# A change to a kernel

A Trainium2 kernel in Tile. Each change is traced through the code before it is run; then its result is given, and at the end why.

## The inputs

From the reference program:

~~~python
D_MODEL = 2048
BATCH = 1
SEQ = 256
DEPTH = 1
HEAD_DIM = 128
N_HEADS = 4
BRANCH_WIDTH = N_HEADS * HEAD_DIM
N_BRANCHES = 4
DIFF_DIM = HEAD_DIM // 2
IDX_HEADS = 16
IDX_DIM = 64
TOPK_MAX = 256
DILATED_CONFIGS = ((128, 1), (512, 4), (2048, 16))
N_BUCKETS = 32
MAX_DISTANCE = 2048
BLOCK_Q = 128
RMS_EPS = 1e-6
N_BIAS_HEADS = 3 * N_HEADS
QKV_COLS = 3 * BRANCH_WIDTH
IN_SIZES = (N_BRANCHES * BRANCH_WIDTH, N_BRANCHES * D_MODEL, QKV_COLS, IDX_HEADS * IDX_DIM,
            IDX_DIM, IDX_HEADS, QKV_COLS, N_HEADS, QKV_COLS, QKV_COLS)
IN_OFFSETS = tuple(int(o) for o in np.cumsum(IN_SIZES)[:-1])
N_IN = int(sum(IN_SIZES))
kernel_name = 'hybrid_dsa_fox_diff_dilated_gated'
_drawn_inputs = setup_inputs
def setup_inputs(seed: int = 0) -> dict:
    key = jax.random.key(seed)
    ks = jax.random.split(key, 13)
    def nrm(k, shape, scale):
        return scale * jax.random.normal(k, shape, jnp.float32)
    return {
        'x': nrm(ks[0], (BATCH, SEQ, D_MODEL), 1.0),
        'norm_w': 1.0 + nrm(ks[1], (DEPTH, D_MODEL), 0.05),
        'w_in': nrm(ks[2], (DEPTH, D_MODEL, N_IN), D_MODEL ** -0.5),
        'fox_b_f': 4.0 + nrm(ks[3], (DEPTH, N_HEADS), 1.0),
        'diff_lq1': nrm(ks[4], (DEPTH, DIFF_DIM), 0.1),
        'diff_lk1': nrm(ks[5], (DEPTH, DIFF_DIM), 0.1),
        'diff_lq2': nrm(ks[6], (DEPTH, DIFF_DIM), 0.1),
        'diff_lk2': nrm(ks[7], (DEPTH, DIFF_DIM), 0.1),
        'diff_subln_w': 1.0 + nrm(ks[8], (DEPTH, HEAD_DIM), 0.05),
        'w_branch': nrm(ks[9], (DEPTH, N_BRANCHES, BRANCH_WIDTH, D_MODEL), BRANCH_WIDTH ** -0.5),
        'w_out': nrm(ks[10], (DEPTH, D_MODEL, D_MODEL), D_MODEL ** -0.5),
        'rel_bias': nrm(ks[11], (N_BUCKETS, N_BIAS_HEADS), 0.5),
        'final_norm_w': 1.0 + nrm(ks[12], (D_MODEL,), 0.05),
    }
def setup_inputs(seed=0):
    import zlib
    import numpy as np
    out = dict(_drawn_inputs(seed))
    spreads = {}
    factors = {'diff_lk1': 7.163, 'diff_lq2': 7.573, 'diff_lk2': 2.886, 'diff_subln_w': 4.313}
    for name, (base, spread) in spreads.items():
        noise = np.random.default_rng([zlib.crc32(name.encode()), seed]).standard_normal(out[name].shape)
        drawn = base * np.exp(spread * noise) if base else spread * noise
        out[name] = jnp.asarray(drawn.astype(out[name].dtype))
    for name, factor in factors.items():
        out[name] = (out[name] * factor).astype(out[name].dtype)
    return out
~~~

## The kernel

This version passes the check below. Parts that the changes do not touch are left out, as marked.

~~~python
# ... lines 1 to 4 stand in the diff
import concourse.tile as tile
from concourse import mybir
from concourse.masks import make_identity
from concourse._compat import with_exitstack
F32 = mybir.dt.float32
F32R = mybir.dt.float32r
AF = mybir.ActivationFunctionType
ALU = mybir.AluOpType
P = 128
S = 256
D = 2048
KC = D // P
# ... lines 17 to 21 left out
NEG = -1.0e30
FILL = -1.0e37
# ... lines 24 to 31 stand in the diff
SIZES = (2048, 8192, 1536, 1024, 64, 16, 1536, 4, 1536, 1536)
OFFS = [0]
for _s in SIZES:
    OFFS.append(OFFS[-1] + _s)
(O_Z, O_G, O_DSA, O_IQ, O_IK, O_IW, O_FOX, O_FF, O_DIFF, O_DIL) = OFFS[:10]
NBUCKETS = 32
VLEN = 383
# ... lines 39 to 42 left out
def shape_constants():
    oh = np.zeros((NBUCKETS + 2, VLEN), np.float32)
    for i in range(VLEN):
# ... lines 46 to 50 left out
        mult = int(d <= 128) + int(d % 4 == 0) + int(d % 16 == 0)
        oh[NBUCKETS + 1, i] = math.log(mult) if mult else NEG
    co = np.zeros((NBUCKETS + 2, 13), np.float32)
    co[NBUCKETS, 0:8] = 1.0
# ... lines 55 to 65 stand in the diff
    nc = tc.nc
    x = x[0]
    w_in = w_in[0]
    w_out = w_out[0]
    w_branch = w_branch[0]
    out = out[0]
# ... lines 72 to 101 stand in the diff
                hi = wp.tile([P, 2048], F32R, name="whi", tag="whi", bufs=SPLIT + 1)
                lo = wp.tile([P, 2048], F32R, name="wlo", tag="wlo", bufs=SPLIT + 1)
            n_ = u.nk * u.n
# ... lines 105 to 116 stand in the diff
    ones = const.tile([P, P], F32, name="ones")
    nc.vector.memset(ones, 1.0)
    ident = const.tile([P, P], F32, name="ident")
    make_identity(nc, ident)
    mhalf = const.tile([P, 4], F32, name="mhalf")
# ... lines 122 to 125 left out
    def row_bcast(name, src, n):
        t_ = const.tile([P, n], F32, name=name)
        nc.gpsimd.dma_start(t_, bass.AP(tensor=src.tensor, offset=src.offset, ap=[[0, P], [1, n]]))
        return t_
    oh_sb = at.tile([34, VLEN], F32, name="oh_sb", tag="rel", bufs=2)
    nc.gpsimd.dma_start(oh_sb, oh)
    co_sb = const.tile([34, 13], F32, name="co_sb")
# ... lines 133 to 139 stand in the diff
    sub_sb = const.tile([P, 1], F32, name="sub_sb")
    nc.gpsimd.dma_start(sub_sb, subln_w.rearrange("o p -> p o"))
    hT = big.tile([P, KC, 2, S], F32R, name="hT", tag="r1")
    xs = big.tile([P, 2, D], F32, name="xs", tag="m")
    nwT = const.tile([P, 16], F32, name="nwT")
# ... lines 145 to 147 left out
    def prep_x(i):
        tps = {}
        for c in (2 * i, 2 * i + 1):
            tps[c] = att_ps("tp")
            for t in range(2):
                nc.tensor.transpose(tps[c][:, t * P:(t + 1) * P], xs[:, t, c * P:(c + 1) * P], ident)
        for c, tp in tps.items():
            src = tp[:, :S]
            nc.scalar.activation(hT[:, c, 0], src, AF.Copy, scale=nwT[:, c:c + 1])
            nc.vector.scalar_tensor_tensor(hT[:, c, 1], src, nwT[:, c:c + 1],
                                           hT[:, c, 0].bitcast(F32),
                                           op0=ALU.mult, op1=ALU.subtract)
# ... lines 160 to 165 stand in the diff
            junk = at.tile([P, D], F32, name="junk", tag="qk")
            nc.scalar.activation(junk, xs[:, t], AF.Square, accum_out=ssq[:, t:t + 1])
            yield
# ... lines 169 to 175 stand in the diff
        yield
        yield
# ... lines 178 to 203 stand in the diff
            nc.vector.scalar_tensor_tensor(lj, lam_in[:, 2 * i], 1.0, lam_in[:, 2 * i + 1],
                                           op0=ALU.mult, op1=ALU.mult, accum_out=lsum[:, i:i + 1])
        yield
        nc.scalar.activation(lsum, lsum, AF.Exp)
        nc.vector.tensor_sub(nlam, lsum[:, 1:2], lsum[:, 0:1])
# ... lines 209 to 236 stand in the diff
                         start=k0 + k == 0, stop=False)
# ... lines 238 to 244 stand in the diff
            def mm(u, part=None, between=None, k0=k0):
                if k0 == 0 and not part:
                    st["ps"] = [ps_of(name) for _ in range(4)]
                ps = st["ps"]
                if part is None:
                    for j in range(4):
                        for k in range(4):
                            T_hi(ps[j], u, k0, j, k)
                            T_lo(ps[j], u, k0, j, k)
                else:
                    for f in (T_hi, T_lo):
                        for k in (2 * part, 2 * part + 1):
                            for j in range(4):
                                f(ps[j], u, k0, j, k)
# ... lines 259 to 270 stand in the diff
        else:
# ... lines 272 to 314 stand in the diff
            T_hi(u.ps, u, 0, 0, k, m=84)
            T_lo(u.ps, u, 0, 0, k, m=84)
    def misc_thread():
        nc.vector.tensor_tensor(kiT, msT[0:64], rrow[0:64], op=ALU.mult)
        for half in (slice(0, 64), slice(64, 128)):
# ... lines 320 to 336 left out
        nc.scalar.activation(fe, fe, AF.Ln, bias=1.0)
# ... lines 338 to 348 left out
        nc.vector.tensor_scalar(ncum, cps[:4, :S], -1.0, None, op0=ALU.mult)
        nc.vector.tensor_copy(cumc.rearrange("p t h -> p (t h)"), cps[:, 256:264])
# ... lines 351 to 370 stand in the diff
        for j in range(4):
            add_halves(qf[:, j], ps[j])
        active.append(("", stack_thread(qf, i)))
    def stack_thread(qf, i):
        for e in range(2):
            yield
            st = V["qi"][i, e] = big.tile([P, 4, S], F32R, name="qi", tag="g", bufs=4)
# ... lines 378 to 380 left out
    selb = [at.tile([P, S], F32, name=f"sc{t}") for t in range(2)]
    def index_thread(t):
        yield
        n = (t + 1) * P
        sc = selb[t]
# ... lines 386 to 410 left out
        for r in range(TOPK // 8):
            nc.vector.max(out=m8, in_=sc[:, :n])
            nc.vector.match_replace(out=sc[:, :n], in_to_replace=m8, in_values=sc[:, :n],
                                    imm_value=MARK)
            if r % 2:
# ... lines 416 to 422 stand in the diff
            nc.tensor.matmul(ps[:, SL[t]], qk[lo_p:hi_p, h, t * P:(t + 1) * P],
                             qk[lo_p:hi_p, 4 + h, :(t + 1) * P], start=True, stop=True)
    def softmax(ps, bias_of):
        lg = at.tile([P, 384], F32, name="lg", tag="lg", bufs=3)
        mx = at.tile([P, 2], F32, name="mx", tag="mx", bufs=6)
        sm = at.tile([P, 2], F32, name="sm", tag="sm", bufs=6)
        for t in range(2):
            b1, b2 = bias_of(t)
            src = ps[:, SL[t]]
            if b2 is not None:
                nc.vector.tensor_tensor(lg[:, SL[t]], src, b2, op=ALU.add)
                src = lg[:, SL[t]]
            nc.vector.tensor_tensor_reduce(out=lg[:, SL[t]], in0=src, in1=b1, scale=1.0,
                                           scalar=MARK, op0=ALU.add, op1=ALU.max,
                                           accum_out=mx[:, t:t + 1])
        nc.vector.tensor_scalar(mx, mx, -1.0, None, op0=ALU.mult)
        for t in range(2):
            nc.scalar.activation(lg[:, SL[t]], lg[:, SL[t]], AF.Exp, bias=mx[:, t:t + 1],
                                 accum_out=sm[:, t:t + 1])
        return lg, sm
    def transposed(pr):
        tp = att_ps("ptp")
# ... lines 445 to 447 left out
        pt = at.tile([P, 384], F32, name="pt", tag="pt", bufs=2)
        nc.scalar.activation(pt, tp[:, :384], AF.Copy)
        return pt
    def scaled(e, r):
        for t in range(2):
# ... lines 453 to 459 stand in the diff
            nc.vector.scalar_tensor_tensor(y, o, scale, V["sz"][:, h], op0=ALU.mult, op1=ALU.mult)
        yield
        nc.scalar.activation(yT[:, h, 0], y, AF.Copy)
        nc.vector.tensor_tensor(yT[:, h, 1], y, yT[:, h, 0].bitcast(F32), op=ALU.subtract)
    def head_thread(b, h):
        if h == 0:
            V["yT"] = big.tile([P, 4, 2, S], F32R, name="yT", tag="y")
        for _ in range(2 * h):
            yield
# ... lines 469 to 479 stand in the diff
        yield
        pt = transposed(e)
        yield
        o = att_ps("o")
        vs = slice(h * P, (h + 1) * P)
# ... lines 485 to 488 left out
    def diff_thread(b, h):
        if h == 0:
            V["yT"] = big.tile([P, 4, 2, S], F32R, name="yT", tag="y")
        for _ in range(2 * h):
            yield
        er = []
# ... lines 495 to 501 stand in the diff
        nc.vector.reciprocal(r1, r1)
        nc.vector.tensor_scalar(r1, r1, nlam, None, op0=ALU.mult)
# ... lines 504 to 510 left out
        yield
        o = att_ps("od")
        vs = slice(h * P, (h + 1) * P)
        v = V["v"]
# ... lines 515 to 521 stand in the diff
                                 accum_out=ms[:, t:t + 1])
        nc.gpsimd.tensor_scalar(ms, ms, 1.0 / P, EPS, op0=ALU.mult, op1=ALU.add)
        nc.gpsimd.tensor_tensor(ms, ms, mhalf[:, :2], op=ALU.pow)
        yield
        for t in range(2):
            nc.vector.tensor_scalar(on[:, t * P:(t + 1) * P], o[:, t * P:(t + 1) * P],
                                    ms[:, t:t + 1], 1.0 - LAMBDA_INIT,
                                    op0=ALU.mult, op1=ALU.mult)
        yield
        yield
        ot = att_ps("otd")
        for t in range(2):
# ... lines 534 to 546 stand in the diff
            V["mT"] = big.tile([P, KC, 2, S], F32R, name="mT", tag="r1")
        mT = V["mT"]
        m = V["m"]
        for i2 in range(2):
            tp = att_ps("mtp2")
            for i in range(2):
                for t in range(2):
                    nc.tensor.transpose(tp[:, i * S + t * P:i * S + (t + 1) * P],
                                        m[:, n, t, (2 * i2 + i) * P:(2 * i2 + i + 1) * P], ident)
            c = 4 * n + 2 * i2
            src = tp.rearrange("p (i s) -> p i s", i=2)
# ... lines 558 to 563 stand in the diff
                V["m"] = big.tile([P, 4, 2, 512], F32, name="m", tag="m")
            m, g = V["m"], V["g"][n]
            for t in range(2):
                if b == 0:
# ... lines 568 to 575 stand in the diff
        actx.close()
        mg = ctx.enter_context(tc.tile_pool(name="mg", bufs=1))
        V["mg"] = mg
        xf = V["xf"] = mg.tile([P, 2, D], F32, name="xf")
# ... lines 580 to 582 left out
        nc.gpsimd.dma_start(fw, bass.AP(tensor=final_w.tensor, offset=final_w.offset,
                                        ap=[[0, P], [1, D]]))
        V["fs"] = mg.tile([P, 2, 5], F32, name="fs")
    def out_col(ps, t, c0, n, i, scale=True):
        xf, fw, fs = V["xf"], V["fw"], V["fs"]
        sl = slice(c0, c0 + n)
        nc.vector.tensor_tensor(xf[:, t, sl], ps, xf[:, t, sl], op=ALU.add)
        sq = V["mg"].tile([P, 512], F32, name="sq", tag="sq", bufs=2)
        nc.scalar.activation(sq[:, :n], xf[:, t, sl], AF.Square, accum_out=fs[:, t, i:i + 1])
        if scale:
            nc.gpsimd.tensor_tensor(xf[:, t, sl], xf[:, t, sl], fw[:, sl], op=ALU.mult)
    def partial(t):
        part = V["mg"].tile([P, 1], F32, name="part", tag="part", bufs=2)
# ... lines 596 to 598 left out
    def final(t, n, part):
        xf, fs, fw = V["xf"], V["fs"], V["fw"]
        rs = V["mg"].tile([P, 1], F32, name="rs", tag="rs", bufs=2)
# ... lines 602 to 605 left out
        for i in range(4):
            sl = slice(cuts[i], cuts[i + 1])
            if i == 3:
# ... lines 609 to 611 left out
                end = slice(D - n, D)
                nc.vector.scalar_tensor_tensor(xf[:, t, end], xf[:, t, end], rs, fw[:, end],
                                               op0=ALU.mult, op1=ALU.mult)
            elif i == 1:
                nc.scalar.activation(xf[:, t, sl], xf[:, t, sl], AF.Copy, scale=rs)
            else:
                nc.vector.tensor_scalar(xf[:, t, sl], xf[:, t, sl], rs, None, op0=ALU.mult)
# ... lines 619 to 630 stand in the diff
                V["ps"] = [main_ps("ps_o") for _ in range(3)]
            st.append(u)
            tok_mm(V["ps"][0], u, m_act, u.k0, KC, 0)
            if len(st) == 4:
                part = partial(0)
                out_col(V["ps"][0], 0, 1536, 512, 3, scale=False)
                final(0, 512, part)
                for i in range(2):
                    for v_ in st:
                        tok_mm(V["ps"][1 + i][:, :S], v_, m_act, v_.k0, KC, 1,
                               slice(i * S, (i + 1) * S))
                    if i == 1:
# ... lines 643 to 684 stand in the diff
    nc.vector.tensor_copy(nwT, nwp[:, :16])
    prep_x(0)
    split(units[0], parts=4, part=0)
    split(units[0], parts=4, part=1)
# ... lines 689 to 698 left out
    for p_ in range(2 * RAMP):
        i = p_ // 2
        if 0 < p_ < 7:
            prep_x(p_ + 1)
        q_ = p_ + 1
        def ahead():
            if q_ == 1:
# ... lines 706 to 716 stand in the diff
            ahead()
            units[i].mm(units[i], part=p_ % 2)
        if p_ % 2:
            for f in units[i].post:
                f()
            run_threads()
            for f in units[i].start:
# ... lines 724 to 741 stand in the diff
        for f in u.post:
# ... lines 743 to 750 left out
_INS = ['x', 'norm_w', 'w_in', 'fox_b_f', 'diff_lq1', 'diff_lk1', 'diff_lq2', 'diff_lk2',
        'diff_subln_w', 'w_branch', 'w_out', 'rel_bias', 'final_norm_w']
# ... lines 753 to 759 stand in the diff
    for name, a in given:
        a = np.ascontiguousarray(a)
        arrays[f"in_{name}_dram"] = a
        args.append(nc.dram_tensor(f"in_{name}_dram", a.shape, mybir.dt.from_np(a.dtype),
                                   kind="ExternalInput").ap())
    args.append(nc.dram_tensor("out_0_dram", (1, S, D), F32, kind="ExternalOutput").ap())
# ... lines 766 to 769 left out
~~~

## The check

Each version is built for the chip and then run in the instruction-level simulator with its race detector on. The run must end, and the outputs must be finite and agree with the reference within bounds. A version can fail by a data race, a semaphore race, a deadlock, NaN or inf, wrong values, a read of memory that it has not written, or a refusal by the build. The simulator fills memory that was never written with NaN and refuses most reads of bytes that still belong to an earlier tile. Tile gives a tile its slot at its first write; tiles of one tag take their slots in the order in which the code first writes them, while other ready work may be reordered; a deadlock over slots is found when the kernel is built. The race detector takes semaphore waits and drains, with what follows from them, as order. Queue order serves between TensorE's matmuls and transposes, except in the row-tile case below; on another engine it does not order a compute instruction's write after an earlier compute instruction's read, whatever the distance. It also counts as data races, when nothing orders them, two engines on one PSUM bank and 32-partition quadrant, reads included; two matmuls from different row tiles of one tiling mode into one bank and quadrant; and two Pool instructions in which different Q7 cores both read or both write the same 16 partitions, the cores being counted from each operand's start partition. A wait on an engine's compute instruction covers its earlier compute instructions. Most reads of SBUF or PSUM bytes last written under another tensor's name are refused, padding included.

## Change 1, to the kernel above

~~~diff
--- before.py
+++ after.py
@@ -1,4 +1,5 @@
 import math
+from collections import deque
 from contextlib import ExitStack
 import numpy as np
 import concourse.bass as bass
@@ -24,8 +25,8 @@
 MARK = -3.0e38
 TOPK = 64
 HSCALE = P ** -0.5
-RAW_BUFS = 4
 SPLIT = 2
+SLOTS = 5
 WARM = 6
 WARM2 = 4
 RAMP = 6
@@ -55,11 +56,17 @@
     co[NBUCKETS, 12] = 1.0
     co[NBUCKETS + 1, 8:12] = 1.0
     return oh, co
+class Raw:
+    def __init__(self, slot, src, k0, nk, c0, n):
+        self.slot, self.src, self.k0, self.nk, self.c0, self.n = slot, src, k0, nk, c0, n
+        self.tile = None
 class Unit:
-    def __init__(self, src, k0, nk, c0, n, mm, post=(), need=(), start=()):
-        self.src, self.k0, self.nk, self.c0, self.n = src, k0, nk, c0, n
+    def __init__(self, raw, mm, post=(), need=(), start=(), pre=(), frees=None, loads=None):
+        self.raw, self.k0, self.nk, self.n = raw, raw.k0, raw.nk, raw.n
         self.mm, self.post = mm, list(post)
-        self.need, self.start = list(need), list(start)
+        self.need, self.start, self.pre = list(need), list(start), list(pre)
+        self.frees = [raw] if frees is None else list(frees)
+        self.loads = [raw] if loads is None else list(loads)
 @with_exitstack
 def body(ctx: ExitStack, tc, x, norm_w, w_in, fox_b_f, lq1, lk1, lq2, lk2, subln_w,
          w_branch, w_out, rel_bias, final_w, oh, co, out):
@@ -72,30 +79,47 @@
     const = ctx.enter_context(tc.tile_pool(name="const", bufs=1))
     big = ctx.enter_context(tc.tile_pool(name="big", bufs=1))
     wp = ctx.enter_context(tc.tile_pool(name="wp", bufs=3))
-    pm = ctx.enter_context(tc.tile_pool(name="pm", bufs=4, space=bass.MemoryType.PSUM))
+    pm = ctx.enter_context(tc.tile_pool(name="pm", bufs=1, space=bass.MemoryType.PSUM))
     pa = ctx.enter_context(tc.tile_pool(name="pa", bufs=4, space=bass.MemoryType.PSUM))
     dram = ctx.enter_context(tc.tile_pool(name="dram", bufs=1, space=bass.MemoryType.DRAM))
     actx = ExitStack()
     at = actx.enter_context(tc.tile_pool(name="at", bufs=1))
     ctx.enter_context(tc.manual_schedule())
+    banks = deque(range(4))
+    bank_of = {}
     def main_ps(name):
-        return pm.tile([P, 512], F32, name=name, tag="pm")
+        i = banks.popleft()
+        ps = pm.tile([P, 512], F32, name=name, tag=f"pm{i}")
+        bank_of[id(ps)] = (i, ps)
+        return ps
+    def done(*tiles):
+        for ps in tiles:
+            if id(ps) in bank_of:
+                banks.append(bank_of.pop(id(ps))[0])
     def att_ps(name):
         return pa.tile([P, 512], F32, name=name, tag="pa")
-    def load(u, parts=1, part=None):
+    waiting = [deque() for _ in range(SLOTS)]
+    def load(r, parts=1, part=None):
         if not part:
-            u.raw = wp.tile([P, 2048], F32, name="raw", tag="raw", bufs=RAW_BUFS)
-        step = u.nk // parts
-        for i in range(0, u.nk, step) if part is None else (part * step,):
-            dst = u.raw[:, i * u.n:(i + step) * u.n].rearrange("p (k n) -> p k n", k=step)
-            rows = slice((u.k0 + i) * P, (u.k0 + i + step) * P)
-            pieces = u.c0 if isinstance(u.c0, tuple) else ((u.c0, u.n),)
+            r.tile = wp.tile([P, 2048], F32, name="raw", tag=f"raw{r.slot}", bufs=1)
+        step = r.nk // parts
+        for i in range(0, r.nk, step) if part is None else (part * step,):
+            dst = r.tile[:, i * r.n:(i + step) * r.n].rearrange("p (k n) -> p k n", k=step)
+            rows = slice((r.k0 + i) * P, (r.k0 + i + step) * P)
+            pieces = r.c0 if isinstance(r.c0, tuple) else ((r.c0, r.n),)
             o = 0
             for c, n in pieces:
                 with nc.allow_non_contiguous_dma(reason="a few narrow columns"):
                     nc.sync.dma_start(dst[:, :, o:o + n],
-                                      u.src[rows, c:c + n].rearrange("(k p) n -> p k n", p=P))
+                                      r.src[rows, c:c + n].rearrange("(k p) n -> p k n", p=P))
                 o += n
+    def free(raws):
+        for r in raws:
+            if waiting[r.slot]:
+                load(waiting[r.slot].popleft())
+    def sums(u):
+        for to, of in u.pre:
+            nc.vector.tensor_tensor(to.tile, to.tile, of.tile, op=ALU.add)
     def split(u, hi=None, lo=None, parts=1, part=None):
         if not part:
             if hi is None:
@@ -105,12 +129,14 @@
             u.hi = hi[:, :n_].rearrange("p (k n) -> p k n", k=u.nk)
             u.lo = lo[:, :n_].rearrange("p (k n) -> p k n", k=u.nk)
         step = u.nk // parts
-        raw = u.raw[:, :u.nk * u.n].rearrange("p (k n) -> p k n", k=u.nk)
+        raw = u.raw.tile[:, :u.nk * u.n].rearrange("p (k n) -> p k n", k=u.nk)
         for i in range(0, u.nk, step) if part is None else (part * step,):
             s_ = slice(i, i + step)
             nc.scalar.activation(u.hi[:, s_], raw[:, s_], AF.Copy)
             nc.vector.tensor_tensor(u.lo[:, s_], raw[:, s_], u.hi[:, s_].bitcast(F32),
                                     op=ALU.subtract)
+        if part is None or part == parts - 1:
+            free(u.frees)
     nw = const.tile([16, P], F32, name="nw")
     nc.scalar.dma_start(nw, norm_w.rearrange("o (c p) -> (o c) p", p=P))
     nc.scalar.preload_act_table_set("sigmoid_and_others")
@@ -133,7 +159,7 @@
     nc.gpsimd.dma_start(co_sb, co)
     nc.gpsimd.dma_start(co_sb[0:32, 0:12], rel_bias)
     bf_sb = row_bcast("bf_sb", fox_b_f, 4)
-    lam_in = at.tile([P, 4, 64], F32, name="lam_in", tag="t256", bufs=5)
+    lam_in = at.tile([P, 4, 64], F32, name="lam_in", tag="t256", bufs=4)
     for i, s_ in enumerate((lq1, lk1, lq2, lk2)):
         nc.gpsimd.dma_start(lam_in[:, i], bass.AP(tensor=s_.tensor, offset=s_.offset,
                                                   ap=[[0, P], [1, 64]]))
@@ -160,6 +186,7 @@
     ssq = const.tile([P, 2], F32, name="ssq")
     rst = const.tile([P, 2], F32, name="rst")
     rst8 = const.tile([P, 2], F32, name="rst8")
+    rsth = const.tile([P, 2], F32, name="rsth")
     rrow = const.tile([P, S], F32, name="rrow")
     def rms_thread():
         for t in range(2):
@@ -169,7 +196,8 @@
         nc.vector.tensor_scalar(ssq, ssq, 1.0 / D, EPS, op0=ALU.mult, op1=ALU.add)
         nc.gpsimd.tensor_tensor(rst, ssq, mhalf[:, 0:2], op=ALU.pow)
         nc.gpsimd.tensor_scalar(rst8, rst, 0.125, None, op0=ALU.mult)
-        dg = at.tile([P, S], F32, name="dg", tag="t256", bufs=5)
+        nc.gpsimd.tensor_scalar(rsth, rst, HSCALE, None, op0=ALU.mult)
+        dg = at.tile([P, S], F32, name="dg", tag="t256", bufs=4)
         for t in range(2):
             nc.gpsimd.tensor_scalar(dg[:, t * P:(t + 1) * P], ident, rst[:, t:t + 1], None,
                                     op0=ALU.mult)
@@ -178,26 +206,27 @@
         rp = att_ps("rp")
         nc.tensor.matmul(rp[:, :S], ones, dg, start=True, stop=True)
         nc.vector.tensor_copy(rrow, rp[:, :S])
-    def rows4():
-        return rrow[:, None, :].to_broadcast([P, 4, S])
-    bias = at.tile([P, 13, S], F32, name="bias")
     nlam = const.tile([P, 1], F32, name="nlam")
+    mask = at.tile([P, S], F32, name="mask")
+    vdr = dram.tile([13, VLEN], F32, name="vdr")
+    V = {}
+    def toeplitz(dst, h, n):
+        nc.gpsimd.dma_start(dst, bass.AP(tensor=vdr.tensor, offset=vdr.offset + h * VLEN,
+                                         ap=[[1, P], [VLEN, n], [1, S]]))
+    def new_bias(h=None):
+        V["bias"] = at.tile([P, 4, S], F32, name="bias", tag="bias", bufs=1)
+        if h is not None:
+            toeplitz(V["bias"], h, 4)
     def const_thread():
         vps = att_ps("vps")
         nc.tensor.matmul(vps[:13, :VLEN], co_sb, oh_sb, start=True, stop=True)
         vsb = at.tile([13, VLEN], F32, name="vsb", tag="rel", bufs=2)
         nc.vector.tensor_copy(vsb, vps[:13, :VLEN])
         yield
-        vdr = dram.tile([13, VLEN], F32, name="vdr")
         nc.gpsimd.dma_start(vdr, vsb)
         yield
-        bt = big.tile([P, 13, S], F32, name="bt", tag="m")
-        nc.gpsimd.dma_start(bt, bass.AP(tensor=vdr.tensor, offset=vdr.offset,
-                                        ap=[[1, P], [VLEN, 13], [1, S]]))
-        for h0 in range(0, 13, 4):
-            yield
-            h1 = min(h0 + 4, 13)
-            nc.gpsimd.tensor_copy(bias[:, h0:h1], bt[:, h0:h1, ::-1])
+        new_bias(0)
+        toeplitz(mask[:, None, :], 12, 1)
         lj = const.tile([P, 64], F32, name="lj")
         lsum = const.tile([P, 2], F32, name="lsum")
         for i in range(2):
@@ -209,28 +238,31 @@
         nc.vector.tensor_scalar(nlam, nlam, LAMBDA_INIT, None, op0=ALU.subtract)
     def h_act(k):
         return hT[:, k, 0], hT[:, k, 1]
-    def tok_units(src, c0, act, nk, evict, name, n=512, need=(), start=()):
+    def tok_units(src, c0, act, slots, evict, name, need=(), start=()):
         st = {}
         units = []
-        for k0 in range(0, nk, 4):
-            def mm(u, k0=k0):
+        nk = 4 * len(slots)
+        for i, slot in enumerate(slots):
+            def mm(u, k0=4 * i):
                 if k0 == 0:
                     st["ps"] = [main_ps(name) for _ in range(2)]
                 for t in range(2):
-                    tok_mm(st["ps"][t][:, :n], u, act, k0, nk, t)
-            units.append(Unit(src, k0, 4, c0, n, mm))
+                    tok_mm(st["ps"][t], u, act, k0, nk, t)
+            units.append(Unit(Raw(slot, src, 4 * i, 4, c0, 512), mm))
         units[0].need += need
-        units[-1].post.append(lambda: evict(st["ps"]))
+        units[-1].post += [lambda: evict(st["ps"]), lambda: done(*st["ps"])]
         units[-1].start += start
         return units
     def tok_mm(ps, u, act, k0, nk, t, cols=slice(None)):
         ts_ = slice(t * P, (t + 1) * P)
         for k in range(u.nk):
             ahi, alo = act(k0 + k)
-            first, last = k0 + k == 0, k0 + k == nk - 1
-            nc.tensor.matmul(ps, ahi[:, ts_], u.hi[:, k, cols], start=first, stop=False)
-            nc.tensor.matmul(ps, ahi[:, ts_], u.lo[:, k, cols], start=False, stop=False)
-            nc.tensor.matmul(ps, alo[:, ts_], u.hi[:, k, cols], start=False, stop=last)
+            three(ps, (ahi[:, ts_], alo[:, ts_]), u, k, k0 + k == 0, k0 + k == nk - 1, cols)
+    def three(ps, act, u, k, first, last, cols=slice(None), on=False):
+        ahi, alo = act
+        nc.tensor.matmul(ps, ahi, u.hi[:, k, cols], start=first, stop=False, skip_group_check=on)
+        nc.tensor.matmul(ps, alo, u.hi[:, k, cols], start=False, stop=False, skip_group_check=on)
+        nc.tensor.matmul(ps, ahi, u.lo[:, k, cols], start=False, stop=last, skip_group_check=on)
     def T_hi(ps, u, k0, j, k, m=P):
         nc.tensor.matmul(ps[:m], u.hi[:, k, j * P:j * P + m],
                          hT[:, k0 + k].rearrange("p a s -> p (a s)"),
@@ -238,7 +270,7 @@
     def T_lo(ps, u, k0, j, k, m=P):
         nc.tensor.matmul(ps[:m, :S], u.lo[:, k, j * P:j * P + m], hT[:, k0 + k, 0],
                          start=False, stop=k0 + k == KC - 1)
-    def T_units(c0, evict, name, start=(), ps_of=main_ps):
+    def T_units(c0, evict, name, slots, ps_of=main_ps):
         st = {}
         units = []
         for k0 in range(0, KC, 4):
@@ -259,12 +291,11 @@
                             if between is not None:
                                 between()
                                 between = None
-            units.append(Unit(w_in, k0, 4, c0, 512, mm))
-        units[-1].post.append(lambda: evict(st["ps"]))
-        units[-1].start += start
+            units.append(Unit(Raw(slots[k0 // 4], w_in, k0, 4, c0, 512), mm))
+        units[-1].post += [lambda: evict(st["ps"]), lambda: done(*st["ps"])]
         return units
     def add_halves(dst, ps, scale=None, m=P):
-        tmp = at.tile([P, S], F32, name="halves", tag="t256", bufs=5)
+        tmp = at.tile([P, S], F32, name="halves", tag="t256", bufs=4)
         if scale is None:
             nc.scalar.activation(tmp[:m], ps[:m, S:], AF.Copy)
             nc.vector.tensor_tensor(dst, ps[:m, :S], tmp[:m], op=ALU.add)
@@ -272,43 +303,169 @@
             nc.scalar.activation(tmp[:m], ps[:m, S:], AF.Copy, scale=scale)
             nc.vector.scalar_tensor_tensor(dst, ps[:m, :S], scale, tmp[:m],
                                            op0=ALU.mult, op1=ALU.add)
-    V = {}
+    def act_forms(T, pool, tag):
+        V["sf"] = big.tile([P, 2, 8, 2, P], F32R, name="sf", tag="sf")
+        a = pool.tile([P, 2, 8, P], F32, name="asum", tag=tag)
+        for t in range(2):
+            c = T[:, 0:8, :, t * P:(t + 1) * P].bitcast(F32)
+            nc.vector.tensor_tensor(a[:, t], c[:, :, 0], c[:, :, 1], op=ALU.add)
+        yield
+        a11, a12, a21, a22 = a[:, 0, 0:4], a[:, 0, 4:8], a[:, 1, 0:4], a[:, 1, 4:8]
+        nc.vector.tensor_tensor(a22, a21, a22, op=ALU.subtract)
+        nc.vector.tensor_tensor(a21, a11, a21, op=ALU.subtract)
+        nc.vector.tensor_tensor(a11, a22, a11, op=ALU.subtract)
+        nc.vector.tensor_tensor(a12, a11, a12, op=ALU.add)
+        yield
+        for t in range(2):
+            nc.scalar.activation(V["sf"][:, t, :, 0], a[:, t], AF.Copy)
+            nc.vector.tensor_tensor(V["sf"][:, t, :, 1], a[:, t],
+                                    V["sf"][:, t, :, 0].bitcast(F32), op=ALU.subtract)
+    def seven(src, c1, c2, base, ev, name, need=(), start=()):
+        st = {}
+        B11, B12 = Raw(0, src, 0, 4, c1, 512), Raw(1, src, 0, 4, c2, 512)
+        B21, B22 = Raw(3, src, 4, 4, c1, 512), Raw(2, src, 4, 4, c2, 512)
+        def whole(half, k0):
+            t = slice(half * P, (half + 1) * P)
+            return lambda k: (base()[:, k0 + k, 0, t], base()[:, k0 + k, 1, t])
+        def form(half, k0):
+            return lambda k: (V["sf"][:, half, k0 + k, 0], V["sf"][:, half, k0 + k, 1])
+        def product(bank, act, first=False):
+            def mm(u):
+                if first:
+                    st[bank] = main_ps(name)
+                for k in range(4):
+                    three(st[bank], act(k), u, k, first and k == 0, k == 3, on=True)
+            return mm
+        def plain(k0, two):
+            def mm(u):
+                for t, bank in enumerate(two):
+                    new = bank not in st
+                    if new:
+                        st[bank] = main_ps(name)
+                    act = whole(t, k0)
+                    for k in range(4):
+                        three(st[bank], act(k), u, k, new and k == 0, k == 3, on=True)
+            return mm
+        def c(k0, c0, two):
+            return Unit(Raw(4, src, k0, 4, c0, 512), plain(k0, two))
+        def read(f, bank, last=False):
+            def g():
+                f(st[bank])
+                if last:
+                    done(st[bank])
+            return g
+        u1 = Unit(B11, product("Y", whole(0, 0), True), loads=[B11, B12, B22, B21], frees=[],
+                  post=[read(ev.p1, "Y")], need=need)
+        u5 = Unit(B11, product("W", form(1, 4), True), loads=[], frees=[], pre=[(B11, B12)],
+                  post=[read(ev.p5, "W")])
+        c2a = c(8, c2, "ZW")
+        u3 = Unit(B22, product("Z", form(0, 4)), loads=[], frees=[], pre=[(B12, B22)])
+        u6 = Unit(B22, product("Y", form(0, 0)), loads=[], frees=[B11], pre=[(B22, B11)],
+                  post=[read(ev.u2, "Y")])
+        c2b = c(12, c2, "ZW")
+        c2b.post += [read(ev.c12, "Z", True)]
+        u7 = Unit(B12, product("Y", form(1, 0)), loads=[], post=[read(ev.u3, "Y")])
+        u2 = Unit(B21, product("X", whole(0, 4), True), loads=[], frees=[],
+                  post=[read(ev.c22, "W", True)])
+        c1a = c(8, c1, "XY")
+        u4 = Unit(B21, product("Y", whole(1, 4)), loads=[], frees=[B22, B21], pre=[(B21, B22)])
+        c1b = c(12, c1, "XY")
+        c1b.post += [read(ev.c11, "X", True), read(ev.c21, "Y", True), ev.end]
+        c1b.start += start
+        return [u1, u5, c2a, u3, u6, c2b, u7, u2, c1a, u4, c1b]
+    class Tok:
+        def __init__(self, dst, s1, s2, end):
+            self.dst, self.s1, self.s2, self.end = dst, s1, s2, end
+        def p1(self, ps):
+            self.d1, self.d2 = self.dst()
+            nc.scalar.activation(self.d1[:, 0], ps, AF.Copy, scale=self.s1[:, 0:1])
+        def p5(self, ps):
+            nc.scalar.activation(self.d2[:, 0], ps, AF.Copy, scale=self.s2[:, 0:1])
+        def u2(self, ps):
+            d = self.d2[:, 0]
+            nc.vector.scalar_tensor_tensor(d, ps, self.s2[:, 0:1], d, op0=ALU.mult,
+                                           op1=ALU.subtract)
+        def u3(self, ps):
+            nc.scalar.activation(self.d2[:, 1], ps, AF.Copy, scale=self.s2[:, 1:2])
+        def c12(self, ps):
+            d = self.d2[:, 0]
+            nc.vector.scalar_tensor_tensor(d, ps, self.s2[:, 0:1], d, op0=ALU.mult,
+                                           op1=ALU.subtract)
+        def c22(self, ps):
+            d = self.d2[:, 1]
+            nc.vector.scalar_tensor_tensor(d, ps, self.s2[:, 1:2], d, op0=ALU.mult,
+                                           op1=ALU.subtract)
+        def c11(self, ps):
+            d = self.d1[:, 0]
+            nc.vector.scalar_tensor_tensor(d, ps, self.s1[:, 0:1], d, op0=ALU.mult, op1=ALU.add)
+        def c21(self, ps):
+            nc.scalar.activation(self.d1[:, 1], ps, AF.Copy, scale=self.s1[:, 1:2])
+    class Gate(Tok):
+        def c12(self, ps):
+            super().c12(ps)
+            nc.scalar.activation(self.d2[:, 0], self.d2[:, 0], AF.Sigmoid)
+        def c22(self, ps):
+            super().c22(ps)
+            nc.scalar.activation(self.d2[:, 1], self.d2[:, 1], AF.Sigmoid)
+        def c11(self, ps):
+            super().c11(ps)
+            nc.scalar.activation(self.d1[:, 0], self.d1[:, 0], AF.Sigmoid)
+        def c21(self, ps):
+            nc.scalar.activation(self.d1[:, 1], ps, AF.Sigmoid, scale=self.s1[:, 1:2])
     def qkvz_units(b, off, scale, start):
-        def ev_q(ps):
+        def two(names):
+            if b == 0:
+                if "tok" not in V:
+                    V["tok"] = big.tile([P, 4, 2, 512], F32, name="tok", tag="m")
+                return V["tok"][:, names == "zv"], V["tok"][:, 2 + (names == "zv")]
+            return [big.tile([P, 2, 512], F32, name="tok", tag="g", bufs=4) for _ in range(2)]
+        def dst_qk():
+            V["q_"], V["k_"] = d = two("qk")
+            return d
+        def dst_zv():
+            V["z_"] = two("zv")[0] if b == 0 else big.tile([P, 2, 512], F32, name="tok", tag="g",
+                                                           bufs=4)
+            V["v"] = at.tile([P, 2, 512], F32, name="v", tag="v")
+            return V["z_"], V["v"]
+        def turn(src, dst, j0):
+            for j in range(0, 4, 2):
+                tp = att_ps("turn")
+                for i in range(2):
+                    for t in range(2):
+                        nc.tensor.transpose(tp[:, i * S + t * P:i * S + (t + 1) * P],
+                                            src[:, t, (j + i) * P:(j + i + 1) * P], ident)
+                nc.scalar.activation(dst[:, j0 + j:j0 + j + 2],
+                                     tp.rearrange("p (i s) -> p i s", i=2), AF.Copy)
+                yield
+        def qk_thread():
             V["qk"] = at.tile([P, 8, S], F32, name="qk", tag="qk")
-            ev_half(ps, 0, scale)
-        def ev_half(ps, i, sc):
-            for j in range(4):
-                add_halves(V["qk"][:, 4 * i + j], ps[j], sc)
-            part = V["qk"][:, 4 * i:4 * i + 4]
-            nc.gpsimd.tensor_tensor(part, part, rows4(), op=ALU.mult)
-        def ev_v(ps):
-            V["v"] = at.tile([P, 2, 512], F32, name="v", tag="v")
-            for t in range(2):
-                nc.scalar.activation(V["v"][:, t], ps[t], AF.Copy, scale=rst[:, t:t + 1])
-        def ev_z(ps):
+            q_, k_ = V["q_"], V["k_"]
+            yield from turn(q_, V["qk"], 0)
+            yield from turn(k_, V["qk"], 4)
+        def z_thread():
+            z_ = V["z_"]
+            sg = big.tile([P, 2, 512], F32, name="sg", tag="g", bufs=4)
+            nc.scalar.activation(sg, z_, AF.Sigmoid)
+            nc.vector.tensor_tensor(z_, z_, sg, op=ALU.mult)
+            yield
             V["sz"] = at.tile([P, 4, S], F32, name="sz", tag="sz")
-            for j in range(4):
-                add_halves(V["sz"][:, j], ps[j])
-            nc.gpsimd.tensor_tensor(V["sz"], V["sz"], rows4(), op=ALU.mult)
-        def silu_thread():
-            sg = big.tile([P, 4, S], F32, name="sg", tag="g", bufs=4)
-            yield
-            nc.scalar.activation(sg, V["sz"], AF.Sigmoid)
-            yield
-            nc.vector.tensor_tensor(V["sz"], V["sz"], sg, op=ALU.mult)
-        return (T_units(off, ev_q, "ps_q") + T_units(off + 512, lambda ps: ev_half(ps, 1, None), "ps_k")
-                + T_units(O_Z + b * 512, ev_z, "ps_z", start=[silu_thread])
-                + tok_units(w_in, off + 1024, h_act, KC, ev_v, "ps_v", start=start))
+            yield from turn(z_, V["sz"], 0)
+        def end():
+            pass
+        sc = rsth if scale == HSCALE else rst8
+        return (seven(w_in, off, off + 512, lambda: hT, Tok(dst_qk, sc, rst, end), "ps_qk",
+                      start=[("qk", qk_thread)])
+                + seven(w_in, O_Z + b * 512, off + 1024, lambda: hT, Tok(dst_zv, rst, rst, end),
+                        "ps_zv", start=[z_thread] + start))
     ki_hi = at.tile([P, S], F32R, name="ki_hi")
     ki_lo = at.tile([P, S], F32R, name="ki_lo")
-    kiT = at.tile([64, S], F32, name="kiT", tag="t256", bufs=5)
+    kiT = at.tile([64, S], F32, name="kiT", tag="t256", bufs=4)
     wi = at.tile([P, 2, IH], F32, name="wi")
     fl = at.tile([P, 2, 4], F32, name="fl")
     cumc = at.tile([P, 2, 4], F32, name="cumc")
     ncum = at.tile([4, S], F32, name="ncum")
     ncd = dram.tile([4, S], F32, name="ncd")
-    msT = at.tile([P, S], F32, name="msT", tag="t256", bufs=5)
+    msT = at.tile([P, S], F32, name="msT", tag="t256", bufs=4)
     def misc_mm(u):
         u.ps = main_ps("ps_misc")
         for k in range(KC):
@@ -351,20 +508,22 @@
         yield
         nc.gpsimd.dma_start(ncd, ncum)
     def fox_bias(t, h):
-        return bias[:, h] if t else selb[h // 2][:, (h % 2) * P:(h % 2 + 1) * P]
+        return V["bias"][:, h] if t else selb[h // 2][:, (h % 2) * P:(h % 2 + 1) * P]
     def fox_thread():
         ncb = big.tile([P, 4, S], F32, name="ncb", tag="g", bufs=4)
         nc.gpsimd.dma_start(ncb, bass.AP(tensor=ncd.tensor, offset=ncd.offset,
                                          ap=[[0, P], [S, 4], [1, S]]))
+        new_bias()
         yield
         for h in range(NH):
             yield
             for t in range(2):
                 nc.vector.scalar_tensor_tensor(fox_bias(t, h), ncb[:, h, :(t + 1) * P],
-                                               cumc[:, t, h:h + 1], bias[:, 12, BS[t]],
+                                               cumc[:, t, h:h + 1], mask[:, BR[t]],
                                                op0=ALU.add, op1=ALU.add)
     def ev_misc(u):
         add_halves(msT[:84], u.ps, m=84)
+        done(u.ps)
     V["qi"] = {}
     def ev_iq(ps, i):
         qf = big.tile([P, 4, S], F32, name="qf", tag="y")
@@ -416,7 +575,7 @@
                 yield
         nc.vector.tensor_scalar(sc[:, :n], sc[:, :n], MARK, NEG, op0=ALU.not_equal, op1=ALU.mult)
     SL = (slice(0, 128), slice(128, 384))
-    BS = (slice(128, 256), slice(0, 256))
+    BR = (slice(127, None, -1), slice(None, None, -1))
     def logits(ps, h, lo_p, hi_p):
         qk = V["qk"]
         for t in range(2):
@@ -453,7 +612,7 @@
             nc.vector.tensor_scalar(e[:, SL[t]], e[:, SL[t]], r[:, t:t + 1], None, op0=ALU.mult)
     def put_y(h, o, scale=None):
         yT = V["yT"]
-        y = at.tile([P, S], F32, name="y", tag="t256", bufs=5)
+        y = at.tile([P, S], F32, name="y", tag="t256", bufs=4)
         if scale is None:
             nc.vector.tensor_tensor(y, o, V["sz"][:, h], op=ALU.mult)
         else:
@@ -469,11 +628,11 @@
         ps = att_ps("lps")
         logits(ps, h, 0, P)
         if b == 0:
-            e, r = softmax(ps, lambda t: (selb[t][:, :(t + 1) * P], bias[:, h, BS[t]]))
+            e, r = softmax(ps, lambda t: (selb[t][:, :(t + 1) * P], V["bias"][:, h, BR[t]]))
         elif b == 1:
             e, r = softmax(ps, lambda t: (fox_bias(t, h), None))
         else:
-            e, r = softmax(ps, lambda t: (bias[:, 8 + h, BS[t]], None))
+            e, r = softmax(ps, lambda t: (V["bias"][:, h, BR[t]], None))
         yield
         nc.vector.reciprocal(r, r)
         scaled(e, r)
@@ -495,7 +654,7 @@
         for c in range(2):
             ps = att_ps("lps")
             logits(ps, h, 64 * c, 64 * c + 64)
-            er.append(softmax(ps, lambda t: (bias[:, 4 + h, BS[t]], None)))
+            er.append(softmax(ps, lambda t: (V["bias"][:, h, BR[t]], None)))
             yield
         (e0, r0), (e1, r1) = er
         nc.vector.reciprocal(r0, r0)
@@ -515,7 +674,7 @@
         nc.tensor.matmul(o[:, 0:128], pt[:, 0:128], v[:, 0, vs], start=True, stop=True)
         nc.tensor.matmul(o[:, 128:256], pt[:, 128:256], v[:, 0, vs], start=True, stop=False)
         nc.tensor.matmul(o[:, 128:256], pt[:, 256:384], v[:, 1, vs], start=False, stop=True)
-        on = at.tile([P, S], F32, name="on", tag="t256", bufs=5)
+        on = at.tile([P, S], F32, name="on", tag="t256", bufs=4)
         ms = at.tile([P, 2], F32, name="ms", tag="ms", bufs=2)
         for t in range(2):
             nc.scalar.activation(on[:, t * P:(t + 1) * P], o[:, t * P:(t + 1) * P], AF.Square,
@@ -534,13 +693,13 @@
             nc.tensor.transpose(ot[:, t * P:(t + 1) * P], on[:, t * P:(t + 1) * P], ident)
         yield from put_y(h, ot[:, :S], scale=sub_sb[:, 0:1])
     V["g"] = {}
-    def gate_units(b, n):
-        def ev(ps):
-            g = big.tile([P, 2, 512], F32, name="g", tag="g", bufs=4)
-            V["g"][n] = g
-            for t in range(2):
-                nc.scalar.activation(g[:, t], ps[t], AF.Sigmoid, scale=rst[:, t:t + 1])
-        return tok_units(w_in, O_G + b * D + n * 512, h_act, KC, ev, "ps_g")
+    def gate_units(b, i):
+        def dst():
+            for n in (2 * i, 2 * i + 1):
+                V["g"][n] = big.tile([P, 2, 512], F32, name="g", tag="g", bufs=4)
+            return V["g"][2 * i], V["g"][2 * i + 1]
+        c = O_G + b * D + 2 * i * 512
+        return seven(w_in, c, c + 512, lambda: hT, Gate(dst, rst, rst, lambda: None), "ps_g")
     def merge_thread(n):
         yield
         if n == 0:
@@ -558,6 +717,9 @@
             nc.scalar.activation(mT[:, c:c + 2, 0], src, AF.Copy)
             nc.vector.tensor_tensor(mT[:, c:c + 2, 1], src, mT[:, c:c + 2, 0].bitcast(F32),
                                     op=ALU.subtract)
+        if n == 1:
+            yield
+            yield from act_forms(mT, V["mg"], "asum")
     def branch_units(b, n):
         def ev(ps):
             if b == 0 and n == 0:
@@ -568,8 +730,9 @@
                     nc.vector.tensor_tensor(m[:, n, t], ps[t], g[:, t], op=ALU.mult)
                 else:
                     nc.vector.tensor_tensor(g[:, t], ps[t], g[:, t], op=ALU.mult)
-                    nc.gpsimd.tensor_tensor(m[:, n, t], m[:, n, t], g[:, t], op=ALU.add)
-        return tok_units(w_branch[b], n * 512, lambda k: (V["yT"][:, k, 0], V["yT"][:, k, 1]), 4, ev,
+                    nc.vector.tensor_tensor(m[:, n, t], m[:, n, t], g[:, t], op=ALU.add)
+        return tok_units(w_branch[b], n * 512, lambda k: (V["yT"][:, k, 0], V["yT"][:, k, 1]),
+                         (0, 1, 4, 2)[n:n + 1], ev,
                          "ps_b", need=[f"att{b}"] if n == 0 else [],
                          start=[lambda: merge_thread(n)] if b == 3 else [])
     def open_final():
@@ -619,12 +782,37 @@
             nc.sync.dma_start(out[t * P:(t + 1) * P, sl], xf[:, t, sl])
     def m_act(k):
         return V["mT"][:, k, 0], V["mT"][:, k, 1]
-    def out_units(n):
-        if n < 3:
+    class Out:
+        def add(self, ps, t, c, op=ALU.add):
+            d = V["xf"][:, t, c * 512:(c + 1) * 512]
+            if op is ALU.add:
+                nc.vector.tensor_tensor(d, d, ps, op=op)
+            else:
+                nc.vector.tensor_tensor(d, d, ps, op=ALU.subtract)
+        def p1(self, ps):
+            self.add(ps, 0, 0)
+        def p5(self, ps):
+            self.add(ps, 0, 1)
+        def u2(self, ps):
+            self.add(ps, 0, 1, ALU.subtract)
+        def u3(self, ps):
+            self.add(ps, 1, 1, ALU.subtract)
+        def c12(self, ps):
+            out_col(ps, 0, 512, 512, 1)
+        def c22(self, ps):
+            out_col(ps, 1, 512, 512, 1)
+        def c11(self, ps):
+            out_col(ps, 0, 0, 512, 0)
+        def c21(self, ps):
+            out_col(ps, 1, 0, 512, 0)
+        def end(self):
+            pass
+    def out_units(n, slots):
+        if n == 2:
             def ev(ps):
                 for t in range(2):
                     out_col(ps[t], t, n * 512, 512, n)
-            return tok_units(w_out, n * 512, m_act, KC, ev, "ps_o")
+            return tok_units(w_out, n * 512, m_act, slots, ev, "ps_o")
         st = []
         def mm(u):
             if not st:
@@ -643,42 +831,51 @@
                         part = partial(1)
                     out_col(V["ps"][1 + i][:, :S], 1, 1536 + i * S, S, 3 + i, scale=i == 0)
                 final(1, S, part)
-        units = [Unit(w_out, k0, 4, n * 512, 512, mm) for k0 in range(0, KC, 4)]
+        units = [Unit(Raw(slots[i], w_out, 4 * i, 4, n * 512, 512), mm) for i in range(4)]
         units[-1].keep = True
         return units
     def att_threads(b, fn):
         return [(f"att{b}", (lambda h=h: fn(b, h))) for h in range(NH)]
-    misc = Unit(w_in, 0, KC, ((O_IK, 80), (O_FF, 4)), 84, misc_mm, start=[misc_thread, const_thread])
+    misc = Unit(Raw(3, w_in, 0, KC, ((O_IK, 80), (O_FF, 4)), 84), misc_mm,
+                start=[misc_thread, const_thread])
     misc.post.append(lambda: ev_misc(misc))
-    units = T_units(O_IQ, lambda ps: ev_iq(ps, 0), "ps_iq")
+    units = T_units(O_IQ, lambda ps: ev_iq(ps, 0), "ps_iq", (0, 1, 2, 3))
     units[3].start += [rms_thread]
-    units += T_units(O_IQ + 512, lambda ps: ev_iq(ps, 1), "ps_iq", ps_of=att_ps)
+    units += T_units(O_IQ + 512, lambda ps: ev_iq(ps, 1), "ps_iq", (4, 0, 1, 2), ps_of=att_ps)
+    units[4].start += [lambda: act_forms(hT, at, "qk")]
     units += [misc]
     for b, off, scale, fn in ((0, O_DSA, HSCALE, head_thread), (1, O_FOX, HSCALE, head_thread),
                               (2, O_DIFF, 0.125, diff_thread), (3, O_DIL, HSCALE, head_thread)):
         units += qkvz_units(b, off, scale, att_threads(b, fn))
-        for n in range(4):
-            units += gate_units(b, n)
+        for i in range(2):
+            units += gate_units(b, i)
         for n in range(4):
             units += branch_units(b, n)
         if b == 0:
             units[-1].start.append(fox_thread)
+        elif b < 3:
+            units[-1].post.append(lambda b=b: new_bias(4 * b))
     last_gate = len(units) - 5
     units[last_gate + 1].post.insert(0, open_final)
-    for n in range(4):
-        units += out_units(n)
+    units += seven(w_out, 0, 512, lambda: V["mT"], Out(), "ps_o")
+    units += out_units(2, (0, 1, 4, 2))
+    units += out_units(3, (3, 0, 1, 4))
     warm = att_ps("warm")
     def spin(n):
         for _ in range(n):
             nc.tensor.matmul(warm[:, :P], ones, ones, start=True, stop=True)
     load_x(0)
-    load(units[0], 4, 0)
-    load(units[0], 4, 1)
+    load(units[0].raw, 4, 0)
+    load(units[0].raw, 4, 1)
     load_x(1)
-    load(units[0], 2, 1)
+    load(units[0].raw, 2, 1)
     for p_ in range(2, 8):
         load_x(p_)
-        load(units[p_ // 2], 2, p_ % 2)
+        load(units[p_ // 2].raw, 2, p_ % 2)
+    for u in units[4:]:
+        for r in u.loads:
+            waiting[r.slot].append(r)
+    load(waiting[4].popleft())
     spin(WARM)
     nwp = att_ps("nwp")
     nc.tensor.transpose(nwp[:, :16], nw, ident[:16, :16])
@@ -706,11 +903,8 @@
                 prep_x(1)
             if q_ < 2 * RAMP:
                 split(units[q_ // 2], parts=2, part=q_ % 2)
-                if q_ % 2:
-                    load(units[4 + q_ // 2])
             else:
                 split(units[RAMP])
-                load(units[RAMP + RAW_BUFS])
         if p_ == 0:
             units[0].mm(units[0], part=0, between=ahead)
         else:
@@ -724,18 +918,17 @@
                 active.append(("", f()))
     for i in range(RAMP + 1, RAMP + SPLIT):
         split(units[i])
-        load(units[i + RAW_BUFS])
     for i in range(RAMP, len(units)):
         u = units[i]
         if i + SPLIT < len(units):
             v_ = units[i + SPLIT]
             if getattr(v_, "keep", False):
-                split(v_, V["mg"].tile([P, 2048], F32R, name="hi4"),
-                      V["mg"].tile([P, 2048], F32R, name="lo4"))
+                kept = big.tile([P, 2, 2048], F32R, name="kept", tag="m")
+                split(v_, kept[:, 0], kept[:, 1])
             else:
                 split(v_)
-        if i + SPLIT + RAW_BUFS < len(units):
-            load(units[i + SPLIT + RAW_BUFS])
+        if i + SPLIT + 1 < len(units):
+            sums(units[i + SPLIT + 1])
         while any(a[0] in u.need for a in active):
             run_threads(u.need)
         u.mm(u)
@@ -753,7 +946,8 @@
 def kernel(**inputs):
     import concourse.bacc as _bacc
     from concourse.bass_utils import run_bass_kernel_spmd as _run
-    nc = _bacc.Bacc("TRN2", target_bir_lowering=False, num_devices=1)
+    nc = _bacc.Bacc("TRN2", target_bir_lowering=False, num_devices=1,
+                    dynamic_dma_scratch_size=1024)
     arrays, args = {}, []
     given = [(n, inputs[n]) for n in _INS]
     given += list(zip(("onehot", "coef"), shape_constants()))
~~~

### Trace

1. Hunks in diff order.
- Import `deque`; `RAW_BUFS` becomes `SLOTS = 5`.
- `Raw`/`Unit`: weight tiles separate from units, with `pre`, `frees`, `loads`.
- PSUM `pm`: four tags `pm0..pm3`, bufs 1, with `main_ps`/`done`. `load`: tags `raw0..raw4`, bufs 1, with `waiting` and `free`. `sums`: in-place VectorE adds. `split` ends in `free`.
- `t256` 5 to 4 bufs; `rsth` added; `bias` 13 heads to 4, `mask` added, `vdr` kept, reversal by `BR`.
- `tok_units`, `three`, `T_units`; `act_forms` (tile `sf`, tile `asum`), `seven`, `Tok`, `Gate`, rewritten q/k/v/z.
- Fox bias, `done` for misc, heads with `BR`, `gate_units`, `merge_thread(1)` followed by `act_forms`.
- Branch slots and add moved to VectorE; `Out`, `out_units`; list assembly, initial loads, loops, `kept` in tag `m`, DMA scratch 1024.

2. Is the seven-product algebra right? `act_forms` leaves F22 = A21-A22, F21 = A11-A21, F11 = A21-A22-A11, F12 = F11+A12. The banks give P1 = A11 B11, P5 = F22(B11+B12), U2 = P1+F11(B11+B12+B22), U3 = U2+F21(B12+B22).
- C12 = F12 B22 - (U2-P5). Coefficients: B22 F12-F11 = A12; B12 F22-F11 = A11; B11 0. Right.
- C22 = W-U3: B11 0, B12 A21, B22 A22. C21 adds A22(B21+B11+B12+B22): B11 A21, B12 0, B22 0, B21 A22. C11 = P1+A12 B21.
The signs in `u2`, `c12`, `c22` and in `Out` match these, and the k chunks 8..15 are added plainly into Z, W, X, Y.

3. Are the in-place weights read at the right time? Iteration i issues `split(units[i+2])`, then `sums(units[i+3])`. So `pre` of u5 (B11+=B12) follows the split of u1; B12+=B22 follows c2a's; B22+=B11 follows u3's; B21+=B22 follows c1a's. B11 is freed at u6, B12 at u7, B22 and B21 at u4, each its last use. Closed.

4. Raw slots. Units 0..3 hold slots 0..3, and `load(waiting[4].popleft())` takes unit 4. Split of unit 0 frees slot 0 and loads unit 5; units 1, 2, 3 bring units 6, 7 and misc. Unit 5 then brings B11 of the first seven, misc brings B21. Slot 4 runs c2a, c2b, c1a, c1b. Branches use 0, 1, 4, 2, the end 0, 1, 4, 2 and 3, 0, 1, 4. Within each slot, queue order equals the order of last uses, so `r.tile` is set before each split.

5. PSUM banks. A seven takes Y, W, Z, X and returns all four; a branch takes two and returns them; misc returns its one. The last group takes three of four. Accumulation resumes without `start` after a read: the Trainium skill's PSUM page says bits stay until the next `first_mm`, and engine reads do not alter them, so Y keeps adding. Each bank belongs to one group. The next tile under a tag follows the evictions. Closed.

6. Reversed bias: the old table held `bt[255-s]`, and `BS[0]` gave `bt[127..0]`. `slice(127, None, -1)` gives 127..0, and the whole reversed slice 255..0. Fox writes unreversed columns from a reversed mask. `mask` reads 12*383+127+255, the last element of `vdr`. `new_bias(4*b)` comes after branches that needed all `att{b}` threads. Closed.

7. Space: `sf` adds 16384, raw 8192; bias 13312 becomes 5120, `t256` gives back 1024, `rsth` is small. Net about 15.4 KB, against 16384-1024 = 15360 if the default scratch is the full carveout. The total cannot be formed. The largest Pool DMA shrinks from 128*13 to 128*4 runs. The Trainium skill does not say what a 1024-byte scratch holds. `asum` takes 8192 in `mg`, where `hi4`/`lo4` took 16384.

8. Tag `g` (4 bufs) for b=1: q and k tokens leave after `qk_thread`; then `z_`, `sg` and two gates make four. `z_` and `sg` are read within a few units, before the second gate pair. Closed.

9. First `sf`, from `hT`: the thread starts after unit 4. Its three steps come after units 5, 6, 7, and u5 of the first seven is unit 10. Written in time, with `asum` in tag `qk`, whose 8192 bytes equal `junk`'s.

10. Second `sf`, from `mT`: is it written before `w_out`'s u5? Call the b=3 branch units R0..R3, then u1, u5. `start` is handled after `run_threads()` in the printed ramp loop, one step per unit; the tail of the main loop is left out. With the same cadence, `merge_thread(1)` enters after R1. Step 1, after R2, ends at the opening `yield`. Step 2, after R3, writes mT[4..7] and ends at the new `yield`. Step 3, after u1, runs `V["sf"] = big.tile(...)` and the adds into `a`, then yields. Step 4, after u5, forms the combinations. Step 5, one unit later, writes `V["sf"]`.
u5's `product("W", form(1, 4), True)` evaluates `V["sf"][:, 1, 4 + k, 0]` when its `mm` runs, after step 3 and before step 5. It names the new tile, which nothing has written.

11. Does anything hold u5 back? The `while any(a[0] in u.need ...)` loop drains only named threads. `seven(w_out, 0, 512, lambda: V["mT"], Out(), "ps_o")` passes no `need`, and merge threads bear an empty name in the ramp's form of the append. Moving `start` ahead of `run_threads` gains one step: step 4 after u1, the write still after u5. Only two steps per unit would suffice (step 5 after u1). The rms thread's pace agrees with one: its steps after units 4..8 end with `rrow` just as misc_thread is started.

12. Plain chunks under that cadence: thread 2 writes mT[8..11] after u1, before c2a; thread 3 writes mT[12..15] after u5, before c2b. `kept` comes much later than the last read of `m`. These hold, so only the combined forms are late.

13. Weighing: algebra, slots, banks and bias hold. Ranked first is u5 of the output product reading the fresh, unwritten `sf`, on every schedule if the omitted loop steps threads once per unit. Space and the DMA scratch rank behind. The forecast is a read of a never-written tile, with doubt left by the omitted tail.

Verdict before the run: it reads memory that it has not written, or goes out of bounds (chance of passing: 42 in 100).

### Result

The version read memory that it had not written, or went out of bounds.

~~~text
RuntimeError: Attempt to read data for sbuf tensor sf_6425 (id: 802) accessed memory that's potentially conflicting with
  - sf_524 (line 307, id: 71)
~~~

## Trying a fix

Step 10 found this: sf_6425 is the second tile that act_forms makes, sf_524 the earlier owner of those bytes, and u5 is the reader. Naming the merge threads lets the output seven's unused need drain merge_thread(1) before u1, whatever the pace.

~~~diff
--- before.py
+++ after.py
@@ -735,5 +735,5 @@
                          (0, 1, 4, 2)[n:n + 1], ev,
                          "ps_b", need=[f"att{b}"] if n == 0 else [],
-                         start=[lambda: merge_thread(n)] if b == 3 else [])
+                         start=[(f"merge{n}", lambda: merge_thread(n))] if b == 3 else [])
     def open_final():
         actx.close()
@@ -858,5 +858,6 @@
     last_gate = len(units) - 5
     units[last_gate + 1].post.insert(0, open_final)
-    units += seven(w_out, 0, 512, lambda: V["mT"], Out(), "ps_o")
+    units += seven(w_out, 0, 512, lambda: V["mT"], Out(), "ps_o",
+                   need=["merge1"])
     units += out_units(2, (0, 1, 4, 2))
     units += out_units(3, (3, 0, 1, 4))
~~~

The drain puts all writes of the new sf ahead of u5 in the code, so Tile orders the read behind them. No tile or byte is added. The left-out tail likely takes named tuples as it does for att_threads. A fault in the output additions or final norm could still lie hidden, since nothing past this read has been checked. Chance of passing: 83 in 100.

The patched version passed the check.

The patched version passed, which bears out the fault; it was not run on a chip. The patch cures it: `merge_thread(1)` is now traced to its end before u1. It gives up the spread of those steps over u1, u5 and c2a. `act_forms` issues four writes of `sf`, a hi and a lo for each `t`, and all four now come before u5. That the tail takes named tuples was a guess, which the pass fits. The message names the tile and not the reading instruction; that it was u5 follows from the count of step 10. The `mT` chunks for u1, c2a and c2b and the first `act_forms` still rest on counted steps.

## Why change 1 failed

Tile orders accesses as the code traces them, so it cannot put a write that comes later in the code before this read. The check's description adds that most reads of SBUF or PSUM bytes last written under another tensor's name are refused. Before the change `w_out` had no combined forms: its units read `mT` itself through `tok_mm`, a quarter at a time. On a chip (not run) u5 would multiply the old `hT` forms and give wrong outputs.

The trace in hindsight. Step 10 decided it: the write falls in step 5 of the thread, and `V["sf"]` is already replaced in step 3. Steps 10 to 12 rest on the left-out tail of the main loop, taken from the ramp's one-step cadence; the result fits that cadence. The build got as far as the simulator, so the space doubt of step 7 is settled. The patched version leaves slots, banks and bias lines unchanged and passes, so no second fault stood there under the check.

To carry over. Where generator threads produce an operand for units issued by a fixed list, count the yields up to the last write that a reader needs against the units left before that reader, unless the reader's `need` drains the thread, and do it again for each later use of the same helper; here `act_forms` was in time for `hT` and late for `mT`.
